# Re-spacing of the SBUF layout: the persistent filler and the MLP operand overlay

A Trainium2 kernel in raw Bass, reviewed for correctness before it was run.

## The reference

~~~python
import jax, jax.numpy as jnp
from jax import lax
import numpy as np
D_MODEL = 2048
BATCH = 1
SEQ = 512
DEPTH = 1
D_MIX = D_MODEL
D_LRU = D_MIX // 2
N_LRU_BLOCKS = 16
LRU_BLOCK = D_LRU // N_LRU_BLOCKS
CONV_WIDTH = 4
LRU_C = 8.0
D_ATT = D_MIX - D_LRU
ATT_HEAD_DIM = 128
N_ATT_HEADS = D_ATT // ATT_HEAD_DIM
Q_BLOCK = 128
D_FF = 4 * D_MODEL
N_MOD = 6
EPS = 1e-6
D_IN_PROJ = 2 * D_LRU + 3 * D_ATT + N_ATT_HEADS
kernel_name = "hymba_rglru_fox_sandwich_adaln"
def rms_norm(x, g):
    xf = x.astype(jnp.float32)
    y = xf * lax.rsqrt(jnp.mean(jnp.square(xf), axis=-1, keepdims=True) + EPS)
    return (y * g.astype(jnp.float32)).astype(x.dtype)
def modulate(h, shift, scale):
    return h * (1 + scale[:, None, :]) + shift[:, None, :]
def causal_depthwise_conv(u, w, b):
    C = u.shape[-1]
    out = lax.conv_general_dilated(
        u, w[:, None, :], window_strides=(1,), padding=[(CONV_WIDTH - 1, 0)],
        dimension_numbers=("NWC", "WIO", "NWC"), feature_group_count=C)
    return out + b
def rg_lru(xc, w_rg, b_rg, w_ig, b_ig, lam):
    B, S, C = xc.shape
    xb = xc.reshape(B, S, N_LRU_BLOCKS, LRU_BLOCK)
    r = jax.nn.sigmoid(jnp.einsum("bsni,nij->bsnj", xb, w_rg).reshape(B, S, C) + b_rg)
    i = jax.nn.sigmoid(jnp.einsum("bsni,nij->bsnj", xb, w_ig).reshape(B, S, C) + b_ig)
    log_a = -LRU_C * r.astype(jnp.float32) * jax.nn.softplus(-lam.astype(jnp.float32))
    a = jnp.exp(log_a)
    mult = jnp.sqrt(-jnp.expm1(2.0 * log_a))
    bx = mult * (i * xc).astype(jnp.float32)
    def combine(left, right):
        a1, b1 = left
        a2, b2 = right
        return a1 * a2, a2 * b1 + b2
    _, h = lax.associative_scan(combine, (a, bx), axis=1)
    return h.astype(xc.dtype)
def fox_attention(q, k, v, log_f):
    B, S, H, Dh = q.shape
    n_blocks = S // Q_BLOCK
    F = jnp.cumsum(log_f, axis=1).transpose(0, 2, 1)
    qb = q.reshape(B, n_blocks, Q_BLOCK, H, Dh).transpose(1, 0, 2, 3, 4)
    Fq = F.reshape(B, H, n_blocks, Q_BLOCK).transpose(2, 0, 1, 3)
    key_pos = jnp.arange(S)
    scale = Dh ** -0.5
    def attend_block(args):
        qi, Fi, blk = args
        s = jnp.einsum("bqhd,bkhd->bhqk", qi, k, preferred_element_type=jnp.float32) * scale
        bias = Fi[..., :, None] - F[..., None, :]
        q_pos = blk * Q_BLOCK + jnp.arange(Q_BLOCK)
        causal = key_pos[None, :] <= q_pos[:, None]
        logits = jnp.where(causal, s + bias, -jnp.inf)
        p = jax.nn.softmax(logits, axis=-1)
        return jnp.einsum("bhqk,bkhd->bqhd", p.astype(v.dtype), v)
    out = lax.map(attend_block, (qb, Fq, jnp.arange(n_blocks)))
    return out.transpose(1, 0, 2, 3, 4).reshape(B, S, H, Dh)
def setup_inputs(seed: int = 0) -> dict:
    key = jax.random.key(seed)
    ks = jax.random.split(key, 24)
    L, D = DEPTH, D_MODEL
    nrm = jax.random.normal
    def gain(k, n):
        return 1.0 + 0.05 * nrm(k, (L, n), jnp.float32)
    a0 = jax.random.uniform(ks[12], (L, D_LRU), jnp.float32, minval=0.9, maxval=0.999)
    return {
        "x": nrm(ks[0], (BATCH, SEQ, D), jnp.float32),
        "c": nrm(ks[1], (BATCH, D), jnp.float32),
        "w_ada": 0.5 * nrm(ks[2], (L, D, N_MOD * D), jnp.float32) * D ** -0.5,
        "b_ada": 0.01 * nrm(ks[3], (L, N_MOD * D), jnp.float32),
        "g_pre_mix": gain(ks[4], D),
        "g_post_mix": gain(ks[5], D),
        "g_pre_mlp": gain(ks[6], D),
        "g_post_mlp": gain(ks[7], D),
        "w_in": nrm(ks[8], (L, D, D_IN_PROJ), jnp.float32) * D ** -0.5,
        "conv_w": nrm(ks[9], (L, CONV_WIDTH, D_LRU), jnp.float32) * CONV_WIDTH ** -0.5,
        "conv_b": 0.01 * nrm(ks[10], (L, D_LRU), jnp.float32),
        "w_rg": nrm(ks[11], (L, N_LRU_BLOCKS, LRU_BLOCK, LRU_BLOCK), jnp.float32) * LRU_BLOCK ** -0.5,
        "b_rg": 0.01 * nrm(ks[13], (L, D_LRU), jnp.float32),
        "w_ig": nrm(ks[14], (L, N_LRU_BLOCKS, LRU_BLOCK, LRU_BLOCK), jnp.float32) * LRU_BLOCK ** -0.5,
        "b_ig": 0.01 * nrm(ks[15], (L, D_LRU), jnp.float32),
        "lru_lambda": jnp.log(a0) - jnp.log1p(-a0),
        "b_forget": jax.random.uniform(ks[16], (L, N_ATT_HEADS), jnp.float32, minval=1.0, maxval=4.0),
        "g_lru_out": gain(ks[17], D_LRU),
        "g_att_out": gain(ks[18], D_ATT),
        "w_out": nrm(ks[19], (L, D_MIX, D), jnp.float32) * D_MIX ** -0.5,
        "w_ff1": nrm(ks[20], (L, D, D_FF), jnp.float32) * D ** -0.5,
        "w_ff2": nrm(ks[21], (L, D_FF, D), jnp.float32) * D_FF ** -0.5,
    }
def reference(x, c, w_ada, b_ada, g_pre_mix, g_post_mix, g_pre_mlp, g_post_mlp, w_in, conv_w, conv_b,
              w_rg, b_rg, w_ig, b_ig, lru_lambda, b_forget, g_lru_out, g_att_out, w_out, w_ff1, w_ff2):
    B, S, _ = x.shape
    c_act = jax.nn.silu(c)
    split_at = [D_LRU, 2 * D_LRU, 2 * D_LRU + D_ATT, 2 * D_LRU + 2 * D_ATT, 2 * D_LRU + 3 * D_ATT]
    for l in range(DEPTH):
        mod = c_act @ w_ada[l] + b_ada[l]
        sh1, sc1, gt1, sh2, sc2, gt2 = jnp.split(mod, N_MOD, axis=-1)
        h = modulate(rms_norm(x, g_pre_mix[l]), sh1, sc1)
        proj = h @ w_in[l]
        u_lru, u_gate, q, k, v, f_logit = jnp.split(proj, split_at, axis=-1)
        xc = causal_depthwise_conv(u_lru, conv_w[l], conv_b[l])
        y_lru = rg_lru(xc, w_rg[l], b_rg[l], w_ig[l], b_ig[l], lru_lambda[l]) * jax.nn.gelu(u_gate)
        q = q.reshape(B, S, N_ATT_HEADS, ATT_HEAD_DIM)
        k = k.reshape(B, S, N_ATT_HEADS, ATT_HEAD_DIM)
        v = v.reshape(B, S, N_ATT_HEADS, ATT_HEAD_DIM)
        log_f = jax.nn.log_sigmoid((f_logit + b_forget[l]).astype(jnp.float32))
        y_att = fox_attention(q, k, v, log_f).reshape(B, S, D_ATT)
        y = jnp.concatenate([rms_norm(y_lru, g_lru_out[l]), rms_norm(y_att, g_att_out[l])], axis=-1) @ w_out[l]
        x = x + gt1[:, None, :] * rms_norm(y, g_post_mix[l])
        h = modulate(rms_norm(x, g_pre_mlp[l]), sh2, sc2)
        y = jnp.square(jax.nn.relu(h @ w_ff1[l])) @ w_ff2[l]
        x = x + gt2[:, None, :] * rms_norm(y, g_post_mlp[l])
    return x
_drawn_inputs = setup_inputs
def setup_inputs(seed=0):
    import zlib
    import numpy as np
    out = dict(_drawn_inputs(seed))
    spreads = {}
    factors = {'b_ada': 3.546,
     'g_pre_mix': 3.179,
     'g_post_mix': 3.594,
     'g_pre_mlp': 3.634,
     'g_post_mlp': 3.89,
     'conv_b': 8.0,
     'b_rg': 57.955,
     'b_ig': 48.554,
     'g_lru_out': 5.506,
     'g_att_out': 5.555}
    for name, (base, spread) in spreads.items():
        noise = np.random.default_rng([zlib.crc32(name.encode()), seed]).standard_normal(out[name].shape)
        drawn = base * np.exp(spread * noise) if base else spread * noise
        out[name] = __import__('jax').numpy.asarray(drawn.astype(out[name].dtype))
    for name, factor in factors.items():
        out[name] = (out[name] * factor).astype(out[name].dtype)
    return out
~~~

## The kernel before

This version passed the check below.

Parts that the change does not touch are left out, as marked.

~~~python
from contextlib import ExitStack
import concourse.bass as bass
from concourse import mybir
F32 = mybir.dt.float32
F32R = mybir.dt.float32r
ALU = mybir.AluOpType
ACT = mybir.ActivationFunctionType
AX = mybir.AxisListType.X
P = 128
EPS = 1e-6
LRU_C = 8.0
MASKED = -1e30
RING = 4
COLS = 512
LAG = 3
def hybrid_layer(nc, x, c, w_ada, b_ada, g_pre_mix, g_post_mix, g_pre_mlp, g_post_mlp, w_in, conv_w, conv_b,
                 w_rg, b_rg, w_ig, b_ig, lru_lambda, b_forget, g_lru_out, g_att_out, w_out, w_ff1, w_ff2, out):
    S, D = x.shape[1], x.shape[2]
    D_LRU, D_ATT, D_FF = conv_b.shape[1], g_att_out.shape[1], w_ff1.shape[2]
    HEADS = b_forget.shape[1]
    DH = D_ATT // HEADS
    CW = conv_w.shape[1]
    LB = w_rg.shape[2]
    KT = D // P
    NT = S // P
    CT = D_LRU // P
    CHUNKS = 16
    FF = D_FF // CHUNKS
    FT = FF // P
    assert (S, D, DH, KT, NT, CT, FT, CW, HEADS, LB) == (512, 2048, 128, 16, 4, 8, 4, 4, 8, 64)
    x2 = x.rearrange("b s d -> (b s) d")
    out2 = out.rearrange("b s d -> (b s) d")
    w_ada2, w_in2, w_out2, w_ff12, w_ff22 = (w.rearrange("l k n -> (l k) n") for w in (w_ada, w_in, w_out, w_ff1, w_ff2))
    PASSES = [(4, 0, 2), (5, 2, 4), (None, 4, 8)]
    FIRST_UNITS, P_UNIT, Q_UNIT, BACK_UNIT = [], {}, {}, {}
    for which, (_, j0, j1) in enumerate(PASSES):
        for j in range(j0, j1):
            if which:
                BACK_UNIT[j] = len(FIRST_UNITS)
                FIRST_UNITS.append((which, j - j0))
            P_UNIT[j] = len(FIRST_UNITS)
            FIRST_UNITS.append((which, j))
            Q_UNIT[j] = len(FIRST_UNITS)
            FIRST_UNITS.append((None, j))
    assert len(BACK_UNIT) == 6
    DONE_PAIRS = {gi: j1 for gi, _, j1 in PASSES if gi is not None}
    V_FROM = [DONE_PAIRS.get(gi, 0) for gi in range(8)]
    START = [8 * gi - sum(V_FROM[:gi]) for gi in range(9)]
    U_LAST = len(FIRST_UNITS)
    U_PROJ = U_LAST + 2
    U_ATT = U_PROJ + START[8]
    U_OUT = U_ATT + HEADS
    U_MLP = U_OUT + 24
    REST = [(2, 0), (0, 1), (1, 1), (2, 1), (3, 0), (3, 1)]
    def ada_after(n):
        u = n - U_OUT
        return (U_PROJ <= n) + (U_PROJ + 22 <= n < U_PROJ + 45) + (3 <= u < 23 and u % 4 != 2)
    stream, main_pos, ada_pos, ada_of = [], {}, {}, {}
    for n in range(U_MLP):
        main_pos[n] = len(stream)
        stream.append(("w", n))
        ada_of[n] = []
        for _ in range(ada_after(n)):
            a = len(ada_pos)
            ada_of[n].append(a)
            ada_pos[a] = len(stream)
            stream.append(("ada", a))
    POS_MLP = len(stream)
    assert len(ada_pos) == 16 * 8
    HALVES = KT
    PRODUCTS = 14
    W_BEFORE = [1, 1, 1, 1, 1, 1, 1, 1, 1, 1, 2, 2, 2, 0]
    W_MADE = {1: 2, 3: 3, 5: 4, 7: 5, 9: 6, 10: 7, 11: 8, 13: 9}
    assert sum(W_BEFORE) == HALVES
    A11, S_1, S_2, S_4, S_3, A12, A22 = range(7)
    SUM_OF = {1: 1, 2: 2, 4: 3, 6: 4}
    READS_BEFORE = [0, 1, 2, 3, 4, 6, 7]
    LAST = CHUNKS - 1
    LAST_ORDER = (0, 3, 1, 2)
    LAST_COLS = (0, 2, 1, 3)
    SUMS_AT = {14: 0, 20: 1, 26: 2, 28: 3, 33: 4, 36: 5, 40: 6, 45: 7, 52: 8, 57: 9}
    SUMS_IN = {0: 0, 1: 4, 2: 0, 3: 1, 4: 4, 5: 5, 6: 0, 7: 1, 8: 5, 9: 7}
    ADA_COL = [base * D + g * COLS for base in (4, 2, 3, 5) for g in range(4)]
    COLUMNS = {cg: i for i, cg in enumerate((0, 1, 2, 3, 8, 9, 10, 11))}
    ROWS = {cg: i for i, cg in enumerate((4, 5, 6, 7, 12, 13, 14, 15))}
    def width(n):
        return 3 * P if n < U_LAST and FIRST_UNITS[n][0] is None else COLS
    def place(pos):
        return pos % RING, 16 * (pos // RING + 1)
    def unit(n):
        return (*place(main_pos[n]), n % RING)
    def lo_count(n):
        return n + 1
    with ExitStack() as ctx:
        def sb(name, shape, dt=F32):
            return ctx.enter_context(nc.sbuf_tensor(name, shape, dt))
        def sem(name):
            return ctx.enter_context(nc.semaphore(name))
        def overlay(*specs):
            with ExitStack() as phase:
                return [phase.enter_context(nc.sbuf_tensor(n, s, d)) for n, s, d in specs]
        stat = sb("stat", [P, 96])
        raw = sb("raw", [P, RING, 2 * COLS])
        w_hi = sb("w_hi", [P, RING, 2 * COLS], F32R)
        w_lo = sb("w_lo", [P, RING, 2 * COLS], F32R)
        ident = sb("ident", [P, P])
        ones = sb("ones", [P, P])
        causal = sb("causal", [P, P])
        vrow = sb("vrow", [P, P])
        vcol = sb("vcol", [P, 112])
        acc = sb("acc", [P, 2, COLS])
        acc_init = sb("acc_init", [P, COLS])
        g_row = sb("g_row", [P, COLS])
        ssq = sb("ssq", [P, COLS])
        cc = sb("cc", [P, 4, KT])
        A1, S1, A2, S2 = (sb(n, [P, KT]) for n in ("A1", "S1", "A2", "S2"))
        lam = sb("lam", [P, 8, CT])
        wf_raw = sb("wf_raw", [P, KT, HEADS])
        bf = sb("bf", [HEADS, 1])
        eps = sb("eps", [P, 1])
        mod = sb("mod", [P, 4])
        sb("to_line", [P, 56])
        G_PRE_MIX, G_PRE_MLP, CONVW, CONVB, B_RG, B_IG, LAMBDA, G_LRU, G_ATT = 0, 16, 32, 64, 72, 80, 88, 96, 104
        h_hi, x_tok, gst0, xnT, gst1, junk = overlay(
            ("h_hi", [P, KT, COLS], F32R), ("x_tok", [P, NT, D], F32), ("gst0", [P, 8, 2, 256], F32),
            ("xnT", [P, KT, COLS], F32), ("gst1", [P, 8, 2, 256], F32), ("junk", [P, D], F32))
        _, h_lo, hs, rg, ig, ut, wrg, wig, a_sq, sq = overlay(
            ("pad2", [P, KT, COLS], F32), ("h_lo", [P, KT, COLS], F32R), ("hs", [P, CT, COLS], F32),
            ("rg", [P, CT, COLS], F32), ("ig", [P, CT, COLS], F32), ("ut", [P, CT, COLS], F32),
            ("wrg", [P, CT, P], F32), ("wig", [P, CT, P], F32), ("a_sq", [P, 2, COLS], F32), ("sq", [P, COLS], F32))
        yl_hi, yl_lo, ya_hi, ya_lo, yacc, qT, kT, vv, LP, PT, nF, nFm = overlay(
            ("yl_hi", [P, CT, COLS], F32R), ("yl_lo", [P, CT, COLS], F32R), ("ya_hi", [P, HEADS, COLS], F32R),
            ("ya_lo", [P, HEADS, COLS], F32R), ("yacc", [P, NT, 2, COLS], F32), ("qT", [P, HEADS, S], F32),
            ("kT", [P, HEADS, S], F32), ("vv", [P, NT, D_ATT], F32), ("LP", [P, 1280], F32), ("PT", [P, 1280], F32),
            ("nF", [P, 2, S], F32), ("nFm", [P, S], F32))
        _, x1T = overlay(("pad7", [P, KT, COLS], F32), ("x1T", [P, KT, COLS], F32))
        *_, wf_hi, wf_lo = overlay(("pad3", [P, 128 * 256], F32), ("wf_hi", [P, KT, P], F32R), ("wf_lo", [P, KT, P], F32R))
        _, xr, yg, G1, xr2, x1diag, junk2, yq, _, w1_raw = overlay(
            ("pad4", [P, 64 * 256], F32), ("xr", [P, 2, D], F32), ("yg", [P, NT, D], F32), ("G1", [P, D], F32),
            ("xr2", [P, D], F32), ("x1diag", [P, NT, P], F32), ("junk2", [P, COLS], F32), ("yq", [P, 2, COLS], F32),
            ("pad8", [P, 352], F32), ("w1_raw", [P, 2, 2 * COLS], F32))
        x1r, G2, junk3, gated = overlay(("x1r", [P, NT, D], F32), ("G2", [P, D], F32), ("junk3", [P, 2, COLS], F32),
                                        ("gated", [P, 2, 2, COLS], F32))
        junk_x1, = overlay(("junk_x1", [P, D], F32))
        _, op_hi, s_tmp, _, op_lo, u_raw = overlay(
            ("pad5", [P, 64 * 256], F32), ("op_hi", [P, 7, 2, 256], F32R), ("s_tmp", [P, 2, 256], F32),
            ("pad6", [P, 32 * 256], F32), ("op_lo", [P, 7, 2, 256], F32R), ("u_raw", [P, FT, COLS], F32))
        acc_odd = sq
        gst = [(gst0, gst1)[q // 2][:, q % 2 * 4:q % 2 * 4 + 4] for q in range(4)]
        y2 = yg
        w2_x = acc[:, :, :].rearrange("p a b -> p (a b)")
        def h_sum_of(kt):
            return x_tok[:, kt // 4, kt % 4 * COLS:(kt % 4 + 1) * COLS]
        def tile_cols(rows, t, part):
            return rows[:, t, :].rearrange("p (s r c) -> p s r c", s=2, r=2)[:, :, part, :]
        def rest(t, r):
            return y2[:, t, LAST_COLS[2 + r] * COLS:(LAST_COLS[2 + r] + 1) * COLS]
        def u_block(i):
            k0, t0 = {A11: (0, 0), S_3: (0, 0), A12: (2, 0), A22: (2, 256)}[i]
            return u_raw[:, k0:k0 + 2, t0:t0 + 256]
        with ExitStack() as whole:
            banks = [whole.enter_context(nc.psum_tensor(f"bank{b}", [P, COLS], F32)) for b in range(8)]
        pairs = [ctx.enter_context(nc.psum_tensor(f"pair{b}", [P, 2, COLS], F32)) for b in range(4)]
        SET_P, SET_Q = banks[:4], banks[4:]
        f_scr = nc.dram_tensor("f_scratch", [HEADS, S], F32, kind="Internal").ap()
        k_scr = nc.dram_tensor("k_scratch", [2 * 4, P, S], F32, kind="Internal").ap()
        x1_scr = nc.dram_tensor("x1_scratch", [S, D], F32, kind="Internal").ap()
        gate_scr = nc.dram_tensor("gate_scratch", [2, D], F32, kind="Internal").ap()
        raw_in = [sem(f"raw_in{i}") for i in range(RING)]
        hi_ready = sem("hi_ready")
        lo_ready = sem("lo_ready")
        unit_used = sem("unit_used")
        ada_used = sem("ada_used")
        vec_in, c_in, bf_in, wf_in, gw_in = (sem(n) for n in ("vec_in", "c_in", "bf_in", "wf_in", "gw_in"))
        x_in = [sem(f"x_in{t}") for t in range(NT)]
        gst_in = [sem(f"gst_in{i}") for i in range(4)]
        row_added = sem("row_added")
        spilled, spill_stored, kt_in = sem("spilled"), sem("spill_stored"), sem("kt_in")
        sums_added = sem("sums_added")
        init_in = sem("init_in")
        acc_first = sem("acc_first")
        acc_read = sem("acc_read")
        mod_read = sem("mod_read")
        gain_in = sem("gain_in")
        gate_ready = sem("gate_ready")
        const_ready = sem("const_ready")
        vec_turned, vcol_ready = sem("vec_turned"), sem("vcol_ready")
        c_exp, dve_step, act_step, pool_step = (sem(n) for n in ("c_exp", "dve_step", "act_step", "pool_step"))
        lam_exp, kp_ready = sem("lam_exp"), sem("kp_ready")
        x_ssq, x_std, x_scaled, xt_done, xt_copied = (sem(n) for n in ("x_ssq", "x_std", "x_scaled", "xt_done", "xt_copied"))
        h_hi_ready, h_sum, h_lo_ready = (sem(n) for n in ("h_hi_ready", "h_sum", "h_lo_ready"))
        u_copied, conv_done, z_done, sig_done = (sem(n) for n in ("u_copied", "conv_done", "z_done", "sig_done"))
        decay_ready, m_ready, root_ready, ix_ready, bx_ready, scan_done, gelu_done, y_done, ssq_done = (
            sem(n) for n in ("decay_ready", "m_ready", "root_ready", "ix_ready", "bx_ready", "scan_done", "gelu_done",
                             "y_done", "ssq_done"))
        q_copied, k_copied, v_copied = sem("q_copied"), sem("k_copied"), sem("v_copied")
        wf_zero, wf_hi_ready, wf_lo_ready, f_done, f_read, f_exp = (
            sem(n) for n in ("wf_zero", "wf_hi_ready", "wf_lo_ready", "f_done", "f_read", "f_exp"))
        nf_ready, nf_stored, nfm_ready = sem("nf_ready"), sem("nf_stored"), sem("nfm_ready")
        nf_in = [sem(f"nf_in{i}") for i in range(2)]
        row_done, row_std, row_ready = sem("row_done"), sem("row_std"), sem("row_ready")
        yl_hi_ready, yl_lo_ready = sem("yl_hi_ready"), sem("yl_lo_ready")
        score_done, score_read, neg_max, exp_done, prob_ready, pt_done, pt_copied, pv_done = (
            sem(n) for n in ("score_done", "score_read", "neg_max", "exp_done", "prob_ready", "pt_done", "pt_copied", "pv_done"))
        ya_sq, ya_hi_ready, ya_lo_ready, att_ssq = (sem(n) for n in ("ya_sq", "ya_hi_ready", "ya_lo_ready", "att_ssq"))
        half_copied, y_sum, y_sq, y_gated = (sem(n) for n in ("half_copied", "y_sum", "y_sq", "y_gated"))
        mix_std, mix_sum, fin_sum = sem("mix_std"), sem("mix_sum"), sem("fin_sum")
        gw_zero = sem("gw_zero")
        xr_in = [sem(f"xr_in{t}") for t in range(NT)]
        x1_done, x1_ssq, x1_sum, x1_std, x1diag_ready, x1_stored = (
            sem(n) for n in ("x1_done", "x1_ssq", "x1_sum", "x1_std", "x1diag_ready", "x1_stored"))
        x1t_done, x1t_act, x1t_dve, rstd_spread, h2_hi_ready, h2_scaled, h2_lo_ready = (
            sem(n) for n in ("x1t_done", "x1t_act", "x1t_dve", "rstd_spread", "h2_hi_ready", "h2_scaled", "h2_lo_ready"))
        mix_tile, out_tile = sem("mix_tile"), sem("out_tile")
        w1_in = [sem(f"w1_in{i}") for i in range(2)]
        w2_in = [sem(f"w2_in{i}") for i in range(4)]
        w1_hi, w1_lo, w1_used = sem("w1_hi"), sem("w1_lo"), sem("w1_used")
        w1_first_lo = sem("w1_first_lo")
        first_half = sem("first_half")
        w2_sum, w2_hi, w2_lo, product_done, product_read = (
            sem(n) for n in ("w2_sum", "w2_hi", "w2_lo", "product_done", "product_read"))
        relu_done, u_done, u_sum, op_hi_ready, op_lo_ready = (
            sem(n) for n in ("relu_done", "u_done", "u_sum", "op_hi_ready", "op_lo_ready"))
        y2_zero, unit_done, y2_done = sem("y2_zero"), sem("unit_done"), sem("y2_done")
        gate_stored, g1_in, g2_in = sem("gate_stored"), sem("g1_in"), sem("g2_in")
        x1r_in = sem("x1r_in")
        f_ssq, y2_gated, fin_std, out_ready, stored = (sem(n) for n in ("f_ssq", "y2_gated", "fin_std", "out_ready", "stored"))
        XS, XR, RL, RA, YS, YR, X1S, X1R_, FS, FR, NM, ES, X1H = 0, 4, 8, 12, 16, 32, 40, 44, 48, 64, 72, 80, 84
        TURNED = [(0, 0), (0, 1), (0, 2), (0, 3), (1, 0), (1, 1), (1, 2), (2, 0), (2, 1), (2, 2), (2, 3), (3, 0),
                  (3, 1), (3, 2), (1, 3), (3, 3)]
        BY_ACT = [(0, 0), (0, 1), (0, 2), (0, 3), (2, 0), (2, 1), (2, 2), (3, 1), (3, 2), (1, 3), (3, 3)]
        BY_DVE = [(1, 0), (3, 0), (2, 3), (1, 1), (1, 2)]
        def turn_bank(t, g):
            if t % 2 == 0:
                return SET_P[g]
            return {(1, 3): SET_Q[1], (3, 3): SET_Q[0]}.get((t, g), SET_Q[g])
        def turned_wait(engine, t, g):
            if (t, g) in BY_ACT:
                engine.wait_ge(x1t_act, BY_ACT.index((t, g)) + 1)
            else:
                engine.wait_ge(x1t_dve, BY_DVE.index((t, g)) + 1)
        def turned_x1(t, g):
            return (x1T[:, 4 * g:4 * g + 4, t * P:(t + 1) * P], turn_bank(t, g)[:, :].rearrange("p (k n) -> p k n", n=P))
        def col(base, i=0, n=1):
            return vcol[:, base + i:base + i + n]
        w_ff23 = w_ff22.rearrange("(c f) n -> c f n", f=FF)
        def of(ck, per, n):
            loop, later = ck
            return loop * per + (later * per + n)
        block = ctx.enter_context(nc.Block())
        SCORE_AT = {3: (banks[4], 0), 2: (banks[5], 0), 0: (banks[5], 3 * P), 1: (banks[6], 0)}
        LP_AT = [0, P, 3 * P, 6 * P]
        PT_PSUM = {0: (banks[4], 0), 1: (banks[5], 0), 3: (banks[5], 3 * P), 2: (banks[6], 0)}
        PT_AT = {0: 0, 1: 4 * P, 3: 7 * P, 2: 8 * P}
        @block.sync
        def _(sp):
            def slot_free(pos):
                if pos < RING:
                    return
                raw_done(*stream[pos - RING])
            def raw_done(kind, n):
                if kind == "ada":
                    sp.wait_ge(ada_used, n + 1)
                else:
                    sp.wait_ge(lo_ready, lo_count(n))
            def rows(w, r0, c0, tall=2, cols=COLS):
                return w[r0:r0 + tall * P, c0:c0 + cols].rearrange("(k p) n -> p k n", p=P)
            def source(n):
                if n < U_LAST:
                    which, pair = FIRST_UNITS[n]
                    if which is None:
                        return rows(w_in2, pair * 2 * P, COLS, cols=width(n))
                    gi = PASSES[which][0]
                    return rows(w_in2, pair * 2 * P, 0 if gi is None else D_LRU + gi * COLS)
                if n < U_PROJ:
                    return rows(w_in2, (n - U_LAST) * 8 * P, (CT - 1) * P, 8, P)
                if n < U_ATT:
                    g = max(gi for gi in range(8) if START[gi] <= n - U_PROJ)
                    v = n - U_PROJ - START[g] + V_FROM[g]
                    return rows(w_in2, v * 2 * P, D_LRU + g * COLS)
                if n < U_OUT:
                    g, v = divmod(n - U_ATT, 4)
                    return rows(w_out2, v * 2 * P, g * COLS)
                if n < U_MLP:
                    r, v = divmod(n - U_OUT, 4)
                    g, half = REST[r]
                    return rows(w_out2, half * D_LRU + v * 2 * P, g * COLS)
            def load_w1(ck, j):
                sp.dma_start(w1_raw[:, j % 2].rearrange("p (k n) -> p k n", k=2),
                             w_ff12[j * 2 * P:(j + 1) * 2 * P, bass.ds(of(ck, FF, 0), FF)].rearrange("(k p) n -> p k n", p=P)
                             ).then_inc(w1_in[j % 2], 16)
            def load_w2(ck, r, which):
                half, side = ((0, 0), (0, 1), (1, 1), (1, 0))[which]
                c0 = side * (D // 2) + r * COLS
                sp.dma_start(raw[:, which].rearrange("p (k n) -> p k n", k=2),
                             w_ff23[bass.ds(of(ck, 1, 0), 1), half * 2 * P:(half + 1) * 2 * P, c0:c0 + COLS].rearrange("c (k p) n -> p (c k) n", p=P)
                             ).then_inc(w2_in[which], 16)
            def load_init(m):
                if m > 8:
                    sp.wait_ge(acc_first, m - 8)
                elif m:
                    sp.wait_ge(row_added, 16 * (m - 1) + 1)
                parts = ((D + m * 256, 0, 256), (m * 256, 256, 256)) if m < 8 else ((ADA_COL[m - 8], 0, COLS),)
                for c0, at, width in parts:
                    sp.dma_start(acc_init[0:1, at:at + width], b_ada[0:1, c0:c0 + width]).then_inc(init_in, 16)
            def load(pos):
                slot, _ = place(pos)
                kind, n = stream[pos]
                if kind == "ada" and n % 8 == 0:
                    load_init(8 + n // 8)
                slot_free(pos)
                if kind == "ada":
                    cg, r = divmod(n, 8)
                    src = w_ada2[:, ADA_COL[cg]:ADA_COL[cg] + COLS].rearrange("(p k) n -> p k n", p=P)[:, 2 * r:2 * r + 2]
                else:
                    src = source(n)
                cells = src.shape[1] * src.shape[2]
                dst = raw[:, slot, 0:cells].rearrange("p (k n) -> p k n", k=src.shape[1])
                sp.dma_start(dst, src).then_inc(raw_in[slot], 16)
            def start_quarter(j, q):
                i = 4 * j + q
                if q == 0:
                    load_init(j)
                if i >= 4:
                    sp.wait_ge(row_added, 4 * (i - 3))
                for part, base in enumerate((D, 0)):
                    src = w_ada2[:, base + j * 256:base + (j + 1) * 256].rearrange("(p k) n -> p k n", p=P)
                    sp.dma_start(gst[q][:, :, part, :], src[:, 4 * q:4 * q + 4]).then_inc(gst_in[q], 16)
            for t in range(NT):
                sp.dma_start(x_tok[:, t], x2[t * P:(t + 1) * P, :]).then_inc(x_in[t], 16)
            sp.wait_ge(const_ready, 4)
            for j in range(8):
                if j in BACK_UNIT:
                    load(main_pos[BACK_UNIT[j]])
                for q in range(4):
                    start_quarter(j, q)
                for n in (P_UNIT[j], Q_UNIT[j]):
                    load(main_pos[n])
            for pos in range(main_pos[U_LAST], POS_MLP):
                load(pos)
            sp.wait_ge(y_sum, 4)
            load_w1((0, 0), 0)
            load_w1((0, 0), 1)
            for which in range(4):
                raw_done(*stream[-1 - (len(stream) - 1 - which) % RING])
                load_w2((0, 0), 0, which)
# ... lines 347 to 405 left out
        def _(pe):
# ... lines 407 to 515 left out
            GATES_AFTER = {U_PROJ: [0], U_PROJ + 1: [1], U_PROJ + 2: [2], U_PROJ + 3: [3], U_PROJ + 5: [4, 5], U_PROJ + 7: [6, 7]}
# ... lines 517 to 605 left out
            SUMS_READ = {1: (mod_read, 8 + 7), 2: (mod_read, 8 + 8), 3: (gate_ready, 5), 4: (gate_ready, 6), 5: (gate_ready, 7)}
# ... lines 607 to 683 left out
            def product(ck, n, first=False):
# ... lines 685 to 696 left out
                for k in range(2):
                    hi, lo = w_tile(n % 2, k)
                    for tt in range(2):
                        tok = slice(tt * P, (tt + 1) * P)
                        pe.matmul(bank[:, tt, :], op_lo[:, i, k, tok], hi, start=(fresh and k == 0), stop=False, skip_group_check=True)
                        pe.matmul(bank[:, tt, :], op_hi[:, i, k, tok], lo, start=False, stop=False, skip_group_check=True)
                        last = pe.matmul(bank[:, tt, :], op_hi[:, i, k, tok], hi, start=False, stop=(k == 1), skip_group_check=True)
                last.then_inc(product_done, 1)
            def iteration(ck, first=False):
# ... lines 706 to 751 left out
            def last_unit(e, t, bank):
                half = e % 2
                i, tok = ((A11, A12), (S_1, A22))[t // 2][half], slice(t % 2 * P, (t % 2 + 1) * P)
                for k in range(2):
                    hi, lo = w_tile((2, 3, 0, 1)[e % 4], k)
                    pe.matmul(bank, op_lo[:, i, k, tok], hi, start=(half == 0 and k == 0), stop=False)
                    pe.matmul(bank, op_hi[:, i, k, tok], lo, start=False, stop=False)
                    done = pe.matmul(bank, op_hi[:, i, k, tok], hi, start=False, stop=(half == 1 and k == 1))
                return done
            pe.wait_ge(relu_done, 2 * CHUNKS)
# ... lines 762 to 779 left out
        def _(act):
# ... lines 781 to 1059 left out
            def operand_high(ck, i, first=False):
# ... lines 1061 to 1064 left out
                if not first:
                    act.wait_ge(product_done, of(ck, PRODUCTS, 8 + i - PRODUCTS))
                src = s_tmp[:, :, :] if i in (S_1, S_2, S_4) else u_block(i)
                act.activation(op_hi[:, i], src, ACT.Copy).then_inc(op_hi_ready, 1)
            def next_operands(ck):
                rectify(ck, 0)
# ... lines 1071 to 1122 left out
            def last_operand_high(i, src):
                act.wait_ge(product_done, LAST * PRODUCTS + (8 + i - PRODUCTS))
                act.activation(op_hi[:, i], src, ACT.Copy).then_inc(op_hi_ready, 1)
            last_high(0)
            rectify((LAST, 0), 0)
# ... lines 1128 to 1164 left out
        def _(dve):
# ... lines 1166 to 1328 left out
            def softmax_rows(h):
                dve.wait_ge(nf_in[h % 2], 16 * (h // 2 + 1))
                dve.wait_ge(nfm_ready, h + 1)
                for e, i in enumerate((1, 0, 2, 3)):
# ... lines 1333 to 1337 left out
                    L = LP[:, LP_AT[i]:LP_AT[i] + (i + 1) * P]
# ... lines 1339 to 1346 left out
                for i in range(NT):
                    L = LP[:, LP_AT[i]:LP_AT[i] + (i + 1) * P]
# ... lines 1349 to 1518 left out
            def operand_low(ck, i):
                dve.wait_ge(op_hi_ready, of(ck, 7, i + 1))
                src = s_tmp[:, :, :] if i in (S_1, S_2, S_4) else u_block(i)
                dve.tensor_tensor(op_lo[:, i], src, op_hi[:, i].bitcast(F32), ALU.subtract).then_inc(op_lo_ready, 1)
            def operand_total(ck, i):
                s = s_tmp[:, :, :]
                if i != S_1:
                    dve.wait_ge(op_lo_ready, of(ck, 7, {S_2: 2, S_4: 3, S_3: 3}[i]))
# ... lines 1527 to 1537 left out
            TARGETS = ([C11], [C22], [C12], [C12], [C21, C22], [C11], [C21])
# ... lines 1539 to 1555 left out
            def last_operand_low(e, i, src):
                dve.wait_ge(op_hi_ready, LAST * 7 + e + 1)
                dve.tensor_tensor(op_lo[:, i], src, op_hi[:, i].bitcast(F32), ALU.subtract).then_inc(op_lo_ready, 1)
            def iteration(ck, first=False, last=False):
                for n in range(PRODUCTS):
# ... lines 1561 to 1785 left out
_INS = ['x', 'c', 'w_ada', 'b_ada', 'g_pre_mix', 'g_post_mix', 'g_pre_mlp', 'g_post_mlp', 'w_in', 'conv_w', 'conv_b',
        'w_rg', 'b_rg', 'w_ig', 'b_ig', 'lru_lambda', 'b_forget', 'g_lru_out', 'g_att_out', 'w_out', 'w_ff1', 'w_ff2']
def kernel(**inputs):
# ... lines 1789 to 1794 left out
    for name in _INS:
        a = _np.ascontiguousarray(inputs[name])
        arrays[f"in_{name}_dram"] = a
        args.append(nc.dram_tensor(f"in_{name}_dram", a.shape, _mybir.dt.from_np(a.dtype), kind="ExternalInput").ap())
    shape = tuple(inputs["x"].shape)
    args.append(nc.dram_tensor("out_0_dram", shape, _mybir.dt.float32, kind="ExternalOutput").ap())
# ... lines 1801 to 1804 left out
~~~

## The change

The change adjusts where on-chip buffers start. The filler after the persistent tensors grows from 56 to 72 floats, so every overlaid phase buffer starts 64 bytes later. The pad ahead of the Strassen-style MLP operands (`op_hi`, `s_tmp`, `op_lo`, `u_raw`) grows by four floats, so that group sits at its own offset from the other overlays. No instruction, semaphore or shape is altered.

~~~diff
--- before.py
+++ after.py
@@ -118,9 +118,9 @@
         wf_raw = sb("wf_raw", [P, KT, HEADS])
         bf = sb("bf", [HEADS, 1])
         eps = sb("eps", [P, 1])
         mod = sb("mod", [P, 4])
-        sb("to_line", [P, 56])
+        sb("to_line", [P, 72])
         G_PRE_MIX, G_PRE_MLP, CONVW, CONVB, B_RG, B_IG, LAMBDA, G_LRU, G_ATT = 0, 16, 32, 64, 72, 80, 88, 96, 104
         h_hi, x_tok, gst0, xnT, gst1, junk = overlay(
             ("h_hi", [P, KT, COLS], F32R), ("x_tok", [P, NT, D], F32), ("gst0", [P, 8, 2, 256], F32),
             ("xnT", [P, KT, COLS], F32), ("gst1", [P, 8, 2, 256], F32), ("junk", [P, D], F32))
@@ -142,9 +142,9 @@
         x1r, G2, junk3, gated = overlay(("x1r", [P, NT, D], F32), ("G2", [P, D], F32), ("junk3", [P, 2, COLS], F32),
                                         ("gated", [P, 2, 2, COLS], F32))
         junk_x1, = overlay(("junk_x1", [P, D], F32))
         _, op_hi, s_tmp, _, op_lo, u_raw = overlay(
-            ("pad5", [P, 64 * 256], F32), ("op_hi", [P, 7, 2, 256], F32R), ("s_tmp", [P, 2, 256], F32),
+            ("pad5", [P, 64 * 256 + 4], F32), ("op_hi", [P, 7, 2, 256], F32R), ("s_tmp", [P, 2, 256], F32),
             ("pad6", [P, 32 * 256], F32), ("op_lo", [P, 7, 2, 256], F32R), ("u_raw", [P, FT, COLS], F32))
         acc_odd = sq
         gst = [(gst0, gst1)[q // 2][:, q % 2 * 4:q % 2 * 4 + 4] for q in range(4)]
         y2 = yg
~~~

## The check

The check is the build for the chip, then a run in the instruction-level simulator with its race detector on. The run must end, and the outputs must be finite and agree with the reference within bounds. The ways it can end:

A. it passes
B. a data race: two accesses to the same memory (SBUF, PSUM or DRAM) that nothing orders, a PSUM bank conflict among them
C. a semaphore race: a wait that different increments can meet, or an increment or clear that is not ordered with a wait and can change what the wait sees
D. deadlock or hang: instructions wait on each other for ever, whether the build finds the cycle, the simulator stops, or the run times out
E. NaN or inf turns up in an output or on the way
F. wrong values: finite, but they differ from the reference by more than the check allows
G. a read of memory that was never written or still holds another tile's data, or an access out of bounds
H. the build refuses the kernel: no space, an operand or instruction that the hardware rules do not allow, or a check of the builder such as low-precision accumulation
I. the chip stops the program with an error

## The review, before the run

Only addresses change, so semaphore counts, PSUM banks, shapes and loop trips match the version that passed. The open questions are whether everything still fits, and which live buffers now share bytes. All offsets below are floats per partition, measured from the end of the persistent tensors.

**Space.** The persistent tensors sum to about 15,912 floats with 32-byte rounding, plus 72, which gives 15,984. The tallest overlay is the one ending in `w1_raw`: 16384+4096+8192+2048+2048+512+512+1024+352+2048 = 37,216. The total is 53,200, against 208 KiB = 53,248 (the usable size the Trainium skill's SBUF page gives). It fits, narrowly.

**`to_line`.** All overlays shift by the same amount, so their relations to each other are unchanged. Every start stays 4-byte aligned. Safe.

**`pad5`.** This pad moves one overlay against the others. During the MLP these are live together:
- `h_hi` and `h_lo`, 0..16384: untouched, since `op_hi` now starts at 16388 or later.
- `op_hi`, 3584 floats: 16388..19972.
- `s_tmp`, 512 floats: 19972..20484.
- `y2 = yg`, from `pad4` 16384 + `xr` 4096: 20480..28672.
- `op_lo`, 28676..32260, and `u_raw`, 32260..34308: clear of `y2` and of `w1_raw` at 35168.

Before the change `s_tmp` ended exactly at 20480, where `yg` begins. Now its last four floats are `y2[:, 0, 0:4]`. If the allocator rounds the pad up, the overlap is eight floats or more; no rounding removes it. `pad6` is still 8192, so it shifts with the group and does not help.

**Both are live at once.** `y2` accumulates the MLP output over all chunks. Its columns 0..3 of token tile 0 belong to C11 in the first column group, the target of products 0 and 5 in `TARGETS`. `operand_total` writes the whole tile (`s = s_tmp[:, :, :]`) for S_1, S_2 and S_4 of each ordinary chunk. Each rebuild therefore erases the running sum in those columns and leaves S_4 there for the next product to add onto. Even in perfect order, these columns of the accumulator are wrong.

**Is the sharing ordered?** No semaphore was designed for this pair.
- The visible code does not take DVE program order as enough. For S_2 and S_4, `operand_total` waits on `op_lo_ready`, which DVE itself raises, so that `operand_low` has finished reading `s_tmp` before it is rewritten.
- The same protection is now needed between `operand_low` reading `s_tmp` and the adds writing the shared columns of `y2`. The `S_3` total waits only for count 3, while the low part of S_4 is count 4.
- The initial clear of `y2`, signalled by `y2_zero`, must now precede the first `s_tmp` write. Previously it only had to precede the first accumulation.
- The add of product 5 must also complete before the next chunk's S_1 total. Bank reuse through `product_read` and `product_done` may cover this in steady state.
- ACT's reads of `s_tmp` are ordered before `operand_low` by `op_hi_ready`, so that edge holds.

**Other classes.**
- Deadlock: no wait or increment was touched.
- Uninitialised reads: the overlapped bytes are always written, but by one owner or the other, so a read can meet another tile's data.
- NaN: the stray values are ordinary finite sums.
- Build: plain aligned SBUF tensors within capacity.

The least trusted place is the boundary `s_tmp`/`yg` at 20480. The overlap is certain. The race detector should object before the output comparison.

A 2%, B 56%, C 1%, D 1%, E 1%, F 35%, G 2%, H 2%, I 0%

Forecast: B

## The result

The version failed with a data race.

~~~text
RaceCondition: Single-core race (core 0)
WRITE(s_tmp) without proper synchronization with prior op WRITE(yg) which is Pool instruction #100, but this WRITE is only synchronized with Pool instructions through #83.
Prior Instruction I-10613 :  PL Memset wait:S[h2_lo_ready]>=16 out=[dt.float32@yg_set:[[8192, 128], [1, 8192]]] mode=Const constant=0  update:S[y2_zero]++1
Current Instruction I-9781 : DVE TensorTensor wait:S[u_done]>=2 out=[dt.float32@s_tmp_set:[[512, 128], [1, 512]]] in=[dt.float32@u_raw_set+256:[[2048, 128], [512, 2], [1, 256]], dt.float32@u_raw_set+1280:[[2048, 128], [512, 2], [1, 256]]] op=AluOpType.add  update:S[u_sum]++1
~~~

## The repair

A later version passed the same check. Against the failing version:

~~~diff
--- before.py
+++ after.py
@@ -137,20 +137,20 @@
         *_, wf_hi, wf_lo = overlay(("pad3", [P, 128 * 256], F32), ("wf_hi", [P, KT, P], F32R), ("wf_lo", [P, KT, P], F32R))
         _, xr, yg, G1, xr2, x1diag, junk2, yq, _, w1_raw = overlay(
             ("pad4", [P, 64 * 256], F32), ("xr", [P, 2, D], F32), ("yg", [P, NT, D], F32), ("G1", [P, D], F32),
             ("xr2", [P, D], F32), ("x1diag", [P, NT, P], F32), ("junk2", [P, COLS], F32), ("yq", [P, 2, COLS], F32),
             ("pad8", [P, 352], F32), ("w1_raw", [P, 2, 2 * COLS], F32))
         x1r, G2, junk3, gated = overlay(("x1r", [P, NT, D], F32), ("G2", [P, D], F32), ("junk3", [P, 2, COLS], F32),
                                         ("gated", [P, 2, 2, COLS], F32))
         junk_x1, = overlay(("junk_x1", [P, D], F32))
         _, op_hi, s_tmp, _, op_lo, u_raw = overlay(
-            ("pad5", [P, 64 * 256 + 4], F32), ("op_hi", [P, 7, 2, 256], F32R), ("s_tmp", [P, 2, 256], F32),
-            ("pad6", [P, 32 * 256], F32), ("op_lo", [P, 7, 2, 256], F32R), ("u_raw", [P, FT, COLS], F32))
+            ("pad5", [P, 64 * 256], F32), ("op_hi", [P, 7, 2, 256], F32R), ("s_tmp", [P, 2, 256], F32),
+            ("pad6", [P, 32 * 256 + 4], F32), ("op_lo", [P, 7, 2, 256], F32R), ("u_raw", [P, FT, COLS], F32))
         acc_odd = sq
         gst = [(gst0, gst1)[q // 2][:, q % 2 * 4:q % 2 * 4 + 4] for q in range(4)]
         y2 = yg
         w2_x = acc[:, :, :].rearrange("p a b -> p (a b)")
         def h_sum_of(kt):
             return x_tok[:, kt // 4, kt % 4 * COLS:(kt % 4 + 1) * COLS]
         def tile_cols(rows, t, part):
             return rows[:, t, :].rearrange("p (s r c) -> p s r c", s=2, r=2)[:, :, part, :]
         def rest(t, r):
~~~

## Why

**The lines.** The fault is the four floats added to the first pad of the MLP operand overlay: `("pad5", [P, 64 * 256 + 4], F32)`. The overlays are separate layouts laid over the same bytes. Moving one layout moves its tensors against those of the others.

**The arithmetic**, in floats per partition from the start of the overlays:
- `yg` follows `pad4` (16384) and `xr` (2 × 2048 = 4096), so it occupies 20480..28672. `y2 = yg` makes it the MLP accumulator.
- Before the change, `op_hi` took 16384..19968 and `s_tmp` 19968..20480. The two tensors met exactly.
- After the change, `s_tmp` ends at 20484 if the allocator does not round the pad up. Without rounding, its last floats, `s_tmp[:, 1, 252:256]`, are `y2[:, 0, 0:4]`. If the allocator rounds the pad up, the overlap is larger. The printed text does not say which, but no rounding removes it.

**The order of events.** The message names a Pool memset over 8192 columns of `yg`. It waits for `h2_lo_ready>=16` and raises `y2_zero`. This is the clear of the accumulator.

The second access is a DVE add into all 512 floats of `s_tmp`. Its inputs start at `u_raw` 256 and 1280, and 1280 is the block `u_block` gives for `A22: (2, 256)`. The add therefore fits the S_1 total, the only total that `operand_total` exempts from its `op_lo_ready` wait. Its own wait is `u_done>=2`, which fits the first chunk.

Nothing on DVE before that add depends on `y2_zero`. The tool says the write is synchronised with Pool only through #83, while the memset is #100. With disjoint tensors no order between these two was needed, and the version before passed. With shared bytes, two unordered writes on two engines are a race.

**The repair.** Putting `pad5` back to `64 * 256` removes the fault: `s_tmp` again ends at 20480, where `yg` begins. This is a cure. The bytes are separate again, so no ordering between these two tensors is needed.

The other changed line, `("pad6", [P, 32 * 256 + 4], F32)`, does not remove the race. It keeps `op_lo` and `u_raw` where the failing version had them, so only `op_hi` and `s_tmp` move back. Restoring `pad5` with `pad6` left at `32 * 256` would return this group to the layout that passed before, apart from the common shift (not run).

`sb("to_line", [P, 72])` has nothing to do with the fault. It shifts every overlay equally and stays in the version that passed.

**A semaphore alone would not have been enough.** Making DVE wait for `y2_zero` before the first total would order the reported pair. Later totals would still overwrite a running sum in the shared columns, and adds into `y2` would alter `s_tmp`. That follows from the layout and is not run.

**Not settled.** The run stopped at the first race. Whether other pairs on these bytes would also be reported, and how far the output would have been off, is not shown.

## On a chip

Yes, by the code: `s_tmp` and the accumulator `y2` share bytes while both are in use, so the clear and the S_1 total can land in either order, and ordering that pair alone would still leave operand sums in columns of the accumulator (not run). The Trainium skill's page "Trainium Architecture — The Big Picture" says the engines run independently and that unsynchronised access to the same memory is a real hazard.

## The review in hindsight

The forecast was right and so was the cause. The deciding step was computing both layouts from one origin: "Before the change `s_tmp` ended exactly at 20480, where `yg` begins. Now its last four floats are `y2[:, 0, 0:4]`." Checking that both tensors are live in the MLP phase turned an address overlap into a fault.

The review also named the pair the tool reported: "The initial clear of `y2`, signalled by `y2_zero`, must now precede the first `s_tmp` write." It listed this after a longer argument about DVE against DVE, which the run did not reach. The cross-engine pair was the stronger candidate, because the S_1 total skips the one wait visible in `operand_total` and no printed line makes it wait for `y2_zero`.

It kept a large share for wrong values in case hidden waits ordered every pair. With the waiting lines left out, the doubt about the order was reasonable. It also correctly cleared the `to_line` change, which the passing repair keeps.

## What to carry to other kernels

When a pad or filler in a hand-laid overlay changes, recompute the start and end of every tensor behind it against the tensors of the other overlays live in the same phase, and against those of neighbouring phases whose last or first use has to be ordered with it. Tensors that met exactly have no slack, and four floats were enough here. A shift common to all overlays is harmless to their relations if the space still fits; a shift of one overlay changes those relations and has to be checked. Semaphores written for disjoint tensors need not order them once they share bytes.
